# A change to a kernel

A Trainium2 kernel in raw Bass. Each change is traced through the code before it is run; then its result is given, and at the end why.

## The inputs

From the reference program:

~~~python
D_MODEL = 1024
BATCH = 1
SEQ = 512
DEPTH = 1
D_MIX = D_MODEL
CONV_CH = D_MIX // 2
CONV_K = 31
SB_HEADS = 8
SB_HEAD_DIM = (D_MIX - CONV_CH) // SB_HEADS
SB_WIDTH = SB_HEADS * SB_HEAD_DIM
BLOCK_Q = 128
MEM_LEN = 256
MEM_HEADS = 4
MEM_HEAD_DIM = D_MODEL // MEM_HEADS
D_FF = ((8 * D_MODEL // 3 + 127) // 128) * 128
FFN_K = 3
IN_WIDTH = 2 * CONV_CH + 3 * SB_WIDTH
DEEPNORM_ALPHA = (2.0 * DEPTH) ** 0.25
DEEPNORM_BETA = (8.0 * DEPTH) ** -0.25
LN_EPS = 1e-5
kernel_name = "hybrid_conformer_stickbreak_deepnorm_trunk"
_drawn_inputs = setup_inputs
def setup_inputs(seed: int = 0) -> dict:
    key = jax.random.key(seed)
    ks = jax.random.split(key, 32)
    nrm = lambda k, shape, s: jax.random.normal(k, shape, jnp.float32) * s
    gain = lambda k, n: 1.0 + 0.05 * jax.random.normal(k, (DEPTH, n), jnp.float32)
    bias = lambda k, n: 0.01 * jax.random.normal(k, (DEPTH, n), jnp.float32)
    col = jnp.arange(IN_WIDTH)
    v_scale = jnp.where(col >= 2 * CONV_CH + 2 * SB_WIDTH, DEEPNORM_BETA, 1.0).astype(jnp.float32)
    w_in = nrm(ks[2], (DEPTH, D_MODEL, IN_WIDTH), D_MODEL ** -0.5) * v_scale
    return {
        "x": nrm(ks[0], (BATCH, SEQ, D_MODEL), 1.0),
        "mem": nrm(ks[1], (BATCH, MEM_LEN, D_MODEL), 1.0),
        "w_in": w_in,
        "conv_w": nrm(ks[3], (DEPTH, CONV_K, CONV_CH), CONV_K ** -0.5),
        "conv_b": bias(ks[4], CONV_CH),
        "conv_ln_g": gain(ks[5], CONV_CH),
        "conv_ln_b": bias(ks[6], CONV_CH),
        "w_out": nrm(ks[7], (DEPTH, D_MIX, D_MODEL), D_MIX ** -0.5 * DEEPNORM_BETA),
        "ln1_g": gain(ks[8], D_MODEL),
        "ln1_b": bias(ks[9], D_MODEL),
        "mem_wq": nrm(ks[10], (DEPTH, D_MODEL, D_MODEL), D_MODEL ** -0.5),
        "mem_wk": nrm(ks[11], (DEPTH, D_MODEL, D_MODEL), D_MODEL ** -0.5),
        "mem_wv": nrm(ks[12], (DEPTH, D_MODEL, D_MODEL), D_MODEL ** -0.5 * DEEPNORM_BETA),
        "mem_wo": nrm(ks[13], (DEPTH, D_MODEL, D_MODEL), D_MODEL ** -0.5 * DEEPNORM_BETA),
        "ln2_g": gain(ks[14], D_MODEL),
        "ln2_b": bias(ks[15], D_MODEL),
        "ffn_up": nrm(ks[16], (DEPTH, D_MODEL, 2 * D_FF), D_MODEL ** -0.5),
        "ffn_conv_w": nrm(ks[17], (DEPTH, FFN_K, 2 * D_FF), FFN_K ** -0.5),
        "ffn_conv_b": bias(ks[18], 2 * D_FF),
        "ffn_down": nrm(ks[19], (DEPTH, D_FF, D_MODEL), D_FF ** -0.5 * DEEPNORM_BETA),
        "ln3_g": gain(ks[20], D_MODEL),
        "ln3_b": bias(ks[21], D_MODEL),
    }
def setup_inputs(seed=0):
    import zlib
    import numpy as np
    out = dict(_drawn_inputs(seed))
    spreads = {}
    factors = {'conv_b': 8.0,
     'conv_ln_g': 4.317,
     'conv_ln_b': 31.294,
     'ln1_b': 5.465,
     'ln2_b': 5.506,
     'ffn_conv_b': 8.0,
     'ln3_b': 5.509}
    for name, (base, spread) in spreads.items():
        noise = np.random.default_rng([zlib.crc32(name.encode()), seed]).standard_normal(out[name].shape)
        drawn = base * np.exp(spread * noise) if base else spread * noise
        out[name] = __import__('jax').numpy.asarray(drawn.astype(out[name].dtype))
    for name, factor in factors.items():
        out[name] = (out[name] * factor).astype(out[name].dtype)
    return out
~~~

## The kernel

This version passes the check below. Parts that the changes do not touch are left out, as marked.

~~~python
from contextlib import ExitStack
import concourse.bass as bass
from concourse import mybir
F32 = mybir.dt.float32
F32R = mybir.dt.float32r
U8 = mybir.dt.uint8
ALU = mybir.AluOpType
ACT = mybir.ActivationFunctionType
AX = mybir.AxisListType
P = 128
CLAMP = 40.0
NEG = -1.0e30
def decoder_layer(nc, x, mem, w_in, conv_w, conv_b, conv_ln_g, conv_ln_b, w_out, ln1_g, ln1_b,
                  mem_wq, mem_wk, mem_wv, mem_wo, ln2_g, ln2_b,
                  ffn_up, ffn_conv_w, ffn_conv_b, ffn_down, ln3_g, ln3_b, out):
    _, SEQ, D = x.shape
    MEM = mem.shape[1]
    CONV_K, CH = conv_w.shape[1], conv_w.shape[2]
    FK, FF2 = ffn_conv_w.shape[1], ffn_conv_w.shape[2]
    FF = FF2 // 2
    HEADS, HD = 8, (D - CH) // 8
    MHEADS = 4
# ... lines 23 to 25 left out
    KT = D // P
    TT = SEQ // P
    MT = MEM // P
    CT = CH // P
    FT = FF // P
# ... lines 31 to 33 left out
    UP = SEQ + PAD
    RING = 4
    AHEAD = RING - 1
# ... lines 37 to 46 left out
    U_V = len(units)
# ... lines 48 to 52 left out
    U_OUT = len(units)
# ... lines 54 to 58 left out
    U_MO = len(units)
# ... lines 60 to 67 left out
    with ExitStack() as ctx:
        def sem(name):
            return ctx.enter_context(nc.semaphore(name))
        SLAB = 207 * 1024
        SB0 = nc.lookup_mloc(ctx.enter_context(nc.sbuf_tensor("slab", [P, SLAB], U8))).addr
        at_ = [0]
        def place(name, shape, dt=F32, at=None):
            n = 4
            for s in shape[1:]:
                n *= s
            if at is None:
                at = at_[0]
                at_[0] += (n + 63) // 64 * 64
            assert at + n <= SLAB, (name, at, n)
            return nc.alloc_sbuf_tensor_at(name, shape, dt, offset=SB0 + at)
# ... lines 83 to 85 left out
        xres = place("xres", [P, TT, D])
        xt_at = at_[0]
        xt_hi = place("xt_hi", [P, KT, SEQ], F32R)
        xt_lo = place("xt_lo", [P, KT, SEQ], F32R)
        ident = place("ident", [P, P])
        avg = place("avg", [P, P])
        ident_r = place("ident_r", [P, P], F32R)
        negtri_r = place("negtri_r", [P, P], F32R)
        negone_r = place("negone_r", [P, P], F32R)
        hide_r = place("hide_r", [P, P], F32R)
# ... lines 96 to 101 stand in the diff
        lnvar = place("lnvar", [P, TT])
        rstd = place("rstd", [P, TT])
        cmx = place("cmx", [P, MHEADS, TT])
# ... lines 105 to 110 stand in the diff
        kT = place("kT", [P, HEADS // 2, SEQ], at=reg + 8 * KB)
        vtok = place("vtok", [P, TT, HEADS * HD], at=reg + 16 * KB)
        mix_hi = place("mix_hi", [P, KT, SEQ], F32R, at=reg + 24 * KB)
        mix_lo = place("mix_lo", [P, KT, SEQ], F32R, at=reg + 40 * KB)
        mt_hi = place("mt_hi", [P, KT, MEM], F32R, at=reg + 56 * KB)
        mt_lo = place("mt_lo", [P, KT, MEM], F32R, at=reg + 64 * KB)
        mkT = place("mkT", [P, KT, MEM], at=reg + 72 * KB)
        memtok = place("memtok", [P, MT, D], at=reg + 72 * KB)
        cacc = place("cacc", [P, CT, SEQ], at=reg + 80 * KB)
        upad = place("upad", [P, CT, UP], at=reg + 88 * KB)
        csq = place("csq", [P, CT, SEQ], at=reg + 88 * KB)
# ... lines 122 to 127 stand in the diff
        sig = place("sig", [P, SEQ], at=reg + 40 * KB)
        crstd = place("crstd", [P, SEQ], at=reg + 40 * KB)
        SW = 1280
        E = [place(f"E{i}", [P, SW], at=xt_at + 5 * KB * i) for i in range(2)]
# ... lines 132 to 137 stand in the diff
        prT = [place(f"prT{i}", [P, MT, SEQ], at=reg + (64 + 4 * i) * KB) for i in range(2)]
        g_hi = place("g_hi", [P, FT, SEQ], F32R, at=reg)
        g_lo = place("g_lo", [P, FT, SEQ], F32R, at=reg + 4 * FT * SEQ)
        f0 = reg + 8 * FT * SEQ
        yv = [place(f"yv{i}", [P, SEQ], at=f0 + 2 * KB * i) for i in range(2)]
        yg = [place(f"yg{i}", [P, SEQ], at=f0 + 2 * KB * (2 + i)) for i in range(2)]
        bank = [ctx.enter_context(nc.psum_tensor(f"bank{i}", [P, SEQ], F32)) for i in range(8)]
        pA = bank[0:2]
        pT = bank[2:6]
        pX = bank[6:8]
        x_loaded = [sem(f"x_loaded{t}") for t in range(TT)]
        mem_loaded = sem("mem_loaded")
        rows_loaded = sem("rows_loaded")
        ln_loaded = sem("ln_loaded")
        raw_loaded = [sem(f"raw_loaded{s}") for s in range(RING)]
        hi_made, lo_made, unit_used = sem("hi_made"), sem("lo_made"), sem("unit_used")
        consts_made, consts_round = sem("consts_made"), sem("consts_round")
        pad_zeroed = sem("pad_zeroed")
        tr_done, tr_hi, tr_lo = sem("tr_done"), sem("tr_hi"), sem("tr_lo")
        rows_turned, params_ready = sem("rows_turned"), sem("params_ready")
        tile_read = [sem("tile_read0"), sem("tile_read1")]
        sig_made, u_made = sem("sig_made"), sem("u_made")
        tap_done = sem("tap_done")
        v_done, v_read = sem("v_done"), sem("v_read")
        z_done, clamp_made, exp_made, ln_made = sem("z_done"), sem("clamp_made"), sem("exp_made"), sem("ln_made")
        sp_made, sphi_made, splo_made = sem("sp_made"), sem("sphi_made"), sem("splo_made")
        s_done, a_made = sem("s_done"), sem("a_made")
        pv_done, pv_hi, pv_lo = sem("pv_done"), sem("pv_hi"), sem("pv_lo")
        cmean_done, ccent_made, csq_made = sem("cmean_done"), sem("ccent_made"), sem("csq_made")
        cvar_done, cln_made, crstd_made = sem("cvar_done"), sem("cln_made"), sem("crstd_made")
        cnorm_made, cact_made, chi_made, clo_made = sem("cnorm_made"), sem("cact_made"), sem("chi_made"), sem("clo_made")
        cve_made = sem("cve_made")
# ... lines 170 to 175 stand in the diff
        ct_done, ct_read0, ct_read1 = sem("ct_done"), sem("ct_read0"), sem("ct_read1")
        co_done, co_hi, co_lo = sem("co_done"), sem("co_hi"), sem("co_lo")
        yv_made, yg_made = sem("yv_made"), sem("yg_made")
        tv1, tg1, tv2, tg2 = sem("tapv1"), sem("tapg1"), sem("tapv2"), sem("tapg2")
        silu_made, gm_made, ghi_made, glo_made = sem("silu_made"), sem("gm_made"), sem("ghi_made"), sem("glo_made")
        stored = sem("stored")
        J_QK, J_MK, J_MQ = 0, 2 * TT, 2 * TT + KT
        G_MEM, G_LN1, G_LN2 = 2 * TT, 2 * TT + 2 * MT, 4 * TT + 2 * MT
        def turn_bank(g):
            return pT[g - G_MEM] if G_MEM <= g < G_LN1 else pX[g % 2]
# ... lines 186 to 194 left out
        def _(sp):
            def load_unit(u):
                s = u % RING
                if u >= RING:
                    sp.wait_ge(lo_made, u - RING + 1)
                src, _ = units[u]
                k = src.shape[1]
                sp.dma_start(w_raw[s][:, :].rearrange("p (k n) -> p k n", k=k), src).then_inc(raw_loaded[s], 16)
            def load_ln(g, b):
                for i, v in enumerate((g, b)):
                    sp.dma_start(ln_gb[:, i, :], v[0:1, :].broadcast_to([P, D])).then_inc(ln_loaded, 16)
            for t in range(TT):
                sp.dma_start(xres[:, t, :], x[0, t * P:(t + 1) * P, :]).then_inc(x_loaded[t], 16)
            for u in range(NU):
                load_unit(u)
                if u == 1:
                    sp.dma_start(cw_rows[:, :], conv_w[0]).then_inc(rows_loaded, 16)
                    for i, v in enumerate((conv_b, conv_ln_g, conv_ln_b)):
# ... lines 213 to 222 stand in the diff
                    load_ln(ln2_g, ln2_b)
                if u == U_DN:
                    sp.wait_ge(ln_made2, 2 * TT)
                    load_ln(ln3_g, ln3_b)
            for t in range(TT):
                sp.wait_ge(ln_made2, 2 * TT + t + 1)
                sp.dma_start(out[0, t * P:(t + 1) * P, :], xres[:, t, :]).then_inc(stored, 16)
            sp.wait_ge(stored, 16 * TT)
        @block.gpsimd
        def _(pool):
            nc.gpsimd.memset(ident[:, :], 0.0).then_inc(consts_made, 1)
# ... lines 234 to 244 left out
            nc.gpsimd.memset(upad[:, :, 0:PAD], 0.0).then_inc(pad_zeroed, 1)
        @block.scalar
        def _(act):
            def convert(u):
                if u >= NU:
                    return
                s = u % RING
                act.wait_ge(raw_loaded[s], 16 * (u // RING + 1))
                if u >= RING:
                    act.wait_ge(unit_used, u - RING + 1)
                nc.scalar.copy(w_hi[s][:, :], w_raw[s][:, :]).then_inc(hi_made, 1)
            def turn_hi(g, dst, t):
                act.wait_ge(tr_done, g + 1)
                nc.scalar.copy(dst[:, 4 * (g % 2):4 * (g % 2) + 4, t * P:(t + 1) * P],
                               turn_bank(g)[:, :].rearrange("p (k n) -> p k n", k=4)).then_inc(tr_hi, 1)
            def tile(u, j, dst, scale=1.0):
                act.wait_ge(unit_used, u + 1)
                n = dst.shape[1]
# ... lines 263 to 275 stand in the diff
                act.wait_ge(unit_used, 2 * c + 1)
                if c:
                    act.wait_ge(u_made, c)
                nc.scalar.activation(sig[:, :], pA[0][:, :], ACT.Sigmoid).then_inc(sig_made, 1)
                convert(2 * c + 1 + AHEAD)
            for t in range(MT):
                for hf in range(2):
                    turn_hi(G_MEM + 2 * t + hf, mt_hi, t)
            act.wait_ge(consts_made, 8)
            for dst, src in ((ident_r, ident), (negtri_r, negtri), (negone_r, negone), (hide_r, hide)):
                nc.scalar.copy(dst[:, :], src[:, :]).then_inc(consts_round, 1)
# ... lines 287 to 291 left out
            for t in range(TT):
# ... lines 293 to 297 left out
                else:
                    act.wait_ge(unit_used, U_V + RING)
                nc.scalar.copy(vtok[:, t, :], pT[t][:, :]).then_inc(v_read, 1)
            def softplus_parts(h):
# ... lines 302 to 305 left out
                for b, (c0, w) in enumerate(BANKW):
                    act.wait_ge(exp_made, 3 * h + b + 1)
                    e = E[h % 2][:, c0:c0 + w]
                    nc.scalar.activation(e, e, ACT.Ln, bias=1.0).then_inc(ln_made, 1)
# ... lines 310 to 313 left out
            def head_out_hi(h):
                act.wait_ge(pv_done, h + 1)
                p0 = HD * (h % 2)
                nc.scalar.copy(mix_hi[p0:p0 + HD, CT + h // 2, :], pA[0][p0:p0 + HD, :]).then_inc(pv_hi, 1)
            nc.scalar.preload_act_table_set("natural_log_exp_and_others")
            for i in range(KT):
                convert(U_MK + i + AHEAD)
# ... lines 321 to 324 left out
                    softplus_parts(1)
            convert(U_MV0 + AHEAD)
            for h in range(HEADS):
# ... lines 328 to 345 stand in the diff
                                             bias=cp[:, 2 * CT + c:2 * CT + c + 1]).then_inc(cact_made, 1)
                    for c in range(CT):
                        act.wait_ge(cact_made, c + 1)
                        nc.scalar.copy(mix_hi[:, c, :], cacc[:, c, :]).then_inc(chi_made, 1)
# ... lines 350 to 355 left out
            def mem_values(hf, banks):
                act.wait_ge(unit_used, (U_MV0, U_MV1)[hf] + RING)
                for m in range(MT):
                    nc.scalar.copy(mvtok[:, m, hf * H:(hf + 1) * H], banks[m][:, :]).then_inc(mv_read, 1)
            mem_values(0, (pA[1], pX[0]))
            def ln_rstd(n):
                t = n % TT
                act.wait_ge(ve_made, n + 1)
                nc.scalar.activation(lnvar[:, t:t + 1], vareps[:, t:t + 1], ACT.Ln).then_inc(lv_made, 1)
# ... lines 365 to 372 stand in the diff
            ln_rstd(1)
            turn2(G_LN1, 0)
            ln_rstd(2)
            for u in range(3):
                convert(U_MV1 + u)
            turn2(G_LN1, 1)
            ln_rstd(3)
            turn2(G_LN1, 2)
            for u in range(3, 6):
                convert(U_MV1 + u)
            turn2(G_LN1, 3)
# ... lines 384 to 393 left out
            def cross_turn0(h):
                act.wait_ge(ct_done, MT * h + 1)
                if h >= 2:
                    act.wait_ge(co_done, 2 * (h - 1))
                nc.scalar.copy(prT[h % 2][:, 0, :], pX[0][:, :]).then_inc(ct_read0, 1)
            def cross_out_hi(h):
                for d in range(2):
                    act.wait_ge(co_done, 2 * h + d + 1)
                    nc.scalar.copy(mix_hi[:, 2 * h + d, :], pA[d][:, :]).then_inc(co_hi, 1)
            for i in range(KT):
                convert(U_MQ + i + AHEAD)
                tile(U_MQ + i, J_MQ + i, mqT[:, i, :], MHD ** -0.5)
                if i == 5:
# ... lines 407 to 416 stand in the diff
                convert(U_MO + RING + u)
            ln_rstd(TT + 0)
            ln_rstd(TT + 1)
            turn2(G_LN2, 0)
# ... lines 421 to 423 left out
            turn2(G_LN2, 1)
            ln_rstd(TT + 3)
            turn2(G_LN2, 2)
            turn2(G_LN2, 3)
# ... lines 428 to 430 left out
            for i in range(FT):
# ... lines 432 to 435 left out
                nc.scalar.activation(yv[i % 2][:, :], bank[2 * (i % 2)][:, :], ACT.Identity,
                                     scale=fp[:, FK - 1, i:i + 1], bias=fp[:, FK, i:i + 1]).then_inc(yv_made, 1)
                convert(U_UP + 2 * i + 1 + AHEAD)
                act.wait_ge(unit_used, U_UP + 2 * i + 2)
                nc.scalar.activation(yg[i % 2][:, :], bank[2 * (i % 2) + 1][:, :], ACT.Identity,
                                     scale=fp[:, FK - 1, FT + i:FT + i + 1], bias=fp[:, FK, FT + i:FT + i + 1]).then_inc(yg_made, 1)
# ... lines 442 to 451 left out
        def _(dve):
            def convert(u):
                if u >= NU:
                    return
                s = u % RING
                dve.wait_ge(hi_made, u + 1)
                nc.vector.tensor_tensor(w_lo[s][:, :], w_raw[s][:, :], w_hi[s][:, :].bitcast(F32),
                                        ALU.subtract).then_inc(lo_made, 1)
            def turn_lo(g, hi, lo, t):
                dve.wait_ge(tr_hi, g + 1)
                k0 = 4 * (g % 2)
# ... lines 463 to 487 stand in the diff
                if c:
                    conv_taps(6)
                convert(2 * c + 1 + AHEAD)
                dve.wait_ge(unit_used, 2 * c + 2)
                dve.wait_ge(sig_made, c + 1)
                nc.vector.tensor_tensor(upad[:, c, PAD:UP], pA[1][:, :], sig[:, :], ALU.mult).then_inc(u_made, 1)
                conv_taps(6)
            for t in range(MT):
                for hf in range(2):
                    turn_lo(G_MEM + 2 * t + hf, mt_hi, mt_lo, t)
            for i in range(8):
                convert(U_QK + i + AHEAD)
# ... lines 500 to 509 left out
            def softplus(h):
# ... lines 511 to 517 left out
                for b, (c0, w) in enumerate(BANKW):
                    dve.wait_ge(sphi_made, 3 * h + b + 1)
                    nc.vector.tensor_tensor(sp_lo[h % 2][:, c0:c0 + w], E[h % 2][:, c0:c0 + w],
                                            sp_hi[h % 2][:, c0:c0 + w].bitcast(F32), ALU.subtract).then_inc(splo_made, 1)
            def head_out_lo(h):
                dve.wait_ge(pv_hi, h + 1)
                p0 = HD * (h % 2)
                nc.vector.tensor_tensor(mix_lo[p0:p0 + HD, CT + h // 2, :], pA[0][p0:p0 + HD, :],
                                        mix_hi[p0:p0 + HD, CT + h // 2, :].bitcast(F32), ALU.subtract).then_inc(pv_lo, 1)
# ... lines 527 to 538 left out
            conv_taps(len(taps))
            convert(U_MV0 + AHEAD)
            for h in range(HEADS):
                if h:
# ... lines 543 to 560 stand in the diff
                                                ALU.subtract).then_inc(clo_made, 1)
                if h + 2 < HEADS:
                    softplus(h + 2)
# ... lines 564 to 568 left out
            def residual(n, hf):
                t = n % TT
                half = 2 * (n // TT) + hf
                idx = half * TT + t
                if t < TT - 1:
# ... lines 574 to 593 stand in the diff
                dve.wait_ge(rs_made, n + 1)
# ... lines 595 to 616 stand in the diff
            turn2(G_LN1, 3)
            convert(U_MV1 + 6)
            def cross_max(h):
                for i in range(2):
                    dve.wait_ge(cs_done, 2 * h + i + 1)
                    ins = nc.vector.tensor_reduce(cmx[:, h, 2 * i:2 * i + 2],
                                                  pT[2 * (h % 2) + i][:, :].rearrange("p (t m) -> p t m", t=2),
                                                  AX.X, ALU.max, negate=True)
                ins.then_inc(cmax_made, 1)
            def cross_norm(h):
# ... lines 627 to 629 left out
                for t in range(TT):
                    nc.vector.tensor_scalar(pr[h % 2][:, t, :], pr[h % 2][:, t, :], crec[:, h, t:t + 1], None,
                                            ALU.mult).then_inc(cp_made, 1)
            def cross_turn1(h):
                dve.wait_ge(ct_done, MT * h + 2)
                if h >= 2:
                    dve.wait_ge(co_done, 2 * (h - 1))
                nc.vector.tensor_copy(prT[h % 2][:, 1, :], pX[1][:, :]).then_inc(ct_read1, 1)
            def cross_out_lo(h):
                for d in range(2):
                    dve.wait_ge(co_hi, 2 * h + d + 1)
                    nc.vector.tensor_tensor(mix_lo[:, 2 * h + d, :], pA[d][:, :], mix_hi[:, 2 * h + d, :].bitcast(F32),
# ... lines 642 to 657 stand in the diff
            for t in range(TT - 1):
                residual(TT + t, 0)
            for u in range(3):
# ... lines 661 to 674 stand in the diff
                back = FK - 1 - tap
                dve.wait_ge(ready, n + 1)
                nc.vector.scalar_tensor_tensor(y[:, back:SEQ], ps[:, 0:SEQ - back], fp[:, tap, col:col + 1],
                                               y[:, back:SEQ], ALU.mult, ALU.add).then_inc(signal, 1)
            def ffn_gate(i):
                b = i % 2
                dve.wait_ge(silu_made, i + 1)
                nc.vector.tensor_tensor(yv[b][:, :], yv[b][:, :], yg[b][:, :], ALU.mult).then_inc(gm_made, 1)
# ... lines 683 to 685 left out
                nc.vector.tensor_tensor(g_lo[:, i, :], yv[b][:, :], g_hi[:, i, :].bitcast(F32),
                                        ALU.subtract).then_inc(glo_made, 1)
            for i in range(FT):
                b = i % 2
                convert(U_UP + 2 * i + AHEAD)
                ffn_tap(yv[b], bank[2 * b], 1, i, yv_made, i, tv1)
                convert(U_UP + 2 * i + 1 + AHEAD)
                ffn_tap(yg[b], bank[2 * b + 1], 1, FT + i, yg_made, i, tg1)
                ffn_tap(yv[b], bank[2 * b], 0, i, tv1, i, tv2)
# ... lines 695 to 700 stand in the diff
            for u in range(U_DN + RING, U_DN + DN_HALF + RING - last):
                convert(u)
            for t in range(TT - 1):
                residual(2 * TT + t, 0)
            for u in range(U_DN + DN_HALF + RING - last, U_DN + DN_HALF + RING - 1):
                convert(u)
            residual(3 * TT - 1, 0)
# ... lines 708 to 714 stand in the diff
                if g >= 2 and not G_MEM <= g < G_LN1:
                    pe.wait_ge(tr_lo, g - 1)
                for k in range(4):
                    c0 = (4 * (g % 2) + k) * P
# ... lines 719 to 725 stand in the diff
                if hi is mt_hi:
                    t1 = MEM
                dst, hi, lo = dst[:, t0:t1], hi[:, :, t0:t1], lo[:, :, t0:t1]
                s = u % RING
                pe.wait_ge(lo_made, u + 1)
                for k in range(KT):
# ... lines 732 to 734 left out
                    ins = nc.tensor.matmul(dst, wl, hi[:, k, :], start=False, stop=(k == KT - 1))
                return ins
# ... lines 737 to 740 left out
            def tok_part(u, dst, hi, lo, t, k0, first, last):
                s = u % RING
                pe.wait_ge(lo_made, u + 1)
                for kk in range(2):
# ... lines 745 to 748 left out
                    ins = nc.tensor.matmul(dst, xl, wh, start=False, stop=(last and kk == 1))
                return ins
            def tok_tile(u0, n, t, dst, hi, lo, k0, first, last, done, parts=None):
                for r in range(n):
                    if parts:
                        pe.wait_ge(*parts[r])
                    ins = tok_part(u0 + r, dst, hi, lo, t, k0 + 2 * r, first and r == 0, last and r == n - 1)
                    if t == TT - 1:
                        ins.then_inc(unit_used, 1)
                if t < TT - 1 and last:
                    ins.then_inc(done, 1)
            def tok_half(u0, half, t, hi, lo, parts=None):
                if half % 2:
                    pe.wait_ge(tok_read, TT * (half - 1) + t + 1)
                tok_tile(u0, RING, t, pT[t][:, :], hi, lo, 0, True, True, tok_done, parts)
            pe.wait_ge(consts_made, 8)
            for t in range(TT):
# ... lines 766 to 776 stand in the diff
            ins.then_inc(rows_turned, 1)
            pe.wait_ge(tr_lo, 2 * TT)
            for c in range(CT):
                if c:
                    pe.wait_ge(sig_made, c)
                t_tile(2 * c, pA[0], xt_hi, xt_lo).then_inc(unit_used, 1)
                if c:
# ... lines 784 to 790 stand in the diff
            for i in range(2 * TT):
                if i < 2:
                    pe.wait_ge((sig_made, u_made)[i], CT)
                t_proj(U_QK + i, J_QK + i, xt_hi, xt_lo)
            def scores(h):
                p0 = HD * (h % 2)
                for j in (0, 1, 3, 2):
                    b, c0, _ = SEG[j]
                    n = SEQ - j * P
                    nc.tensor.matmul(zbank(h, b)[:, c0:c0 + n], kT[p0:p0 + HD, h // 2, j * P:(j + 1) * P],
                                     qT[p0:p0 + HD, h // 2, j * P:SEQ], start=(j != 3), stop=False,
                                     skip_group_check=True)
                for j in (0, 1, 3, 2):
                    b, c0, _ = SEG[j]
                    ins = nc.tensor.matmul(zbank(h, b)[:, c0:c0 + P], ident_r[:, :], hide_r[:, :], start=False,
                                           stop=True, skip_group_check=True)
                    if j != 1:
                        ins.then_inc(z_done, 1)
            def sums(h):
                pe.wait_ge(splo_made, 3 * (h + 1))
                for j in (0, 1, 3, 2):
                    b, c0, _ = SEG[j]
                    for jj in range(j, TT):
# ... lines 814 to 818 left out
                        ins = nc.tensor.matmul(o, w[:, :], sp_lo[h % 2][:, s0:s0 + n], start=False, stop=True,
                                               skip_group_check=True)
                    if j != 1:
                        ins.then_inc(s_done, 1)
            def head_out(h):
# ... lines 824 to 827 left out
                for j in range(TT):
                    s0, n = SEG[j][2], SEQ - j * P
                    ins = nc.tensor.matmul(pA[0][p0:p0 + HD, j * P:SEQ], vtok[:, j, h * HD:(h + 1) * HD],
                                           A[h % 2][:, s0:s0 + n], start=(j == 0), stop=(j == TT - 1),
                                           skip_group_check=True)
                ins.then_inc(pv_done, 1)
            def conv_average(src, done):
                for c in range(CT):
                    ins = nc.tensor.matmul(pA[1][:, :], avg[:, :], src[:, c, :], start=(c == 0), stop=(c == CT - 1))
                ins.then_inc(done, 1)
            pe.wait_ge(tr_lo, G_LN1)
# ... lines 839 to 850 left out
            def mem_value(u0, r, banks):
                for m in range(MT):
                    ins = tok_part(u0 + r, banks[m][:, :], mt_hi, mt_lo, m, 2 * r, r == 0, r == RING - 1)
                ins.then_inc(unit_used, 1)
            for b in range(2):
                pe.wait_ge(tile_read[b], J_MQ // 2)
            for h in range(HEADS):
# ... lines 858 to 867 stand in the diff
                    pe.wait_ge(a_made, 3 * (h + 1))
                    scores(h + 2)
            banks = (pA[1], pX[0])
# ... lines 871 to 877 left out
            for t in range(TT):
                tok_half(U_OUT, 0, t, mix_hi, mix_lo, parts if t == 0 else None)
# ... lines 880 to 891 left out
            def cross_scores(h):
                if h >= 2:
                    pe.wait_ge(cexp_made, TT * (h - 1))
                for t in range(TT):
                    for d in range(2):
                        k = 2 * h + d
                        ins = nc.tensor.matmul(pT[2 * (h % 2) + t // 2][:, MEM * (t % 2):MEM * (t % 2) + MEM],
                                               mqT[:, k, t * P:(t + 1) * P], mkT[:, k, :],
                                               start=(d == 0), stop=(d == 1))
                    if t % 2:
# ... lines 902 to 907 stand in the diff
                                                  ident[:, :])
                    ins.then_inc(ct_done, 1)
            def cross_out(h):
                pe.wait_ge(ct_read0, h + 1)
                pe.wait_ge(ct_read1, h + 1)
                for d in range(2):
# ... lines 914 to 916 left out
                    for m in range(MT):
                        ins = nc.tensor.matmul(pA[d][:, :], mvtok[:, m, c0:c0 + P], prT[h % 2][:, m, :],
                                               start=(m == 0), stop=(m == MT - 1))
                    ins.then_inc(co_done, 1)
            pe.wait_ge(tr_lo, G_LN2)
            pe.wait_ge(mv_read, 2 * MT)
            for i in range(KT):
                t_proj(U_MQ + i, J_MQ + i, xt_hi, xt_lo)
                if i in (3, 5):
                    pe.wait_ge(tile_read[1], (J_MQ + i - 1) // 2)
                    pe.wait_ge(tile_read[0], (J_MQ + i - 1) // 2)
# ... lines 928 to 937 stand in the diff
            for t in range(TT - 1):
                tok_half(U_MO + RING, 3, t, mix_hi, mix_lo)
            turn2(G_LN2, 0, TT)
            tok_half(U_MO + RING, 3, TT - 1, mix_hi, mix_lo)
            turn2(G_LN2, 1, TT + 1)
            turn2(G_LN2, 2, TT + 2)
            cut = (TT - 1) * P
            pe.wait_ge(tr_lo, G_LN2 + 2 * (TT - 1))
            t_tile(U_UP, bank[0], xt_hi, xt_lo, 0, cut)
            t_tile(U_UP + 1, bank[1], xt_hi, xt_lo, 0, cut)
            turn2(G_LN2, 3, TT + 3)
            pe.wait_ge(tr_lo, G_LN2 + 2 * TT)
            t_tile(U_UP, bank[0], xt_hi, xt_lo, cut, SEQ).then_inc(unit_used, 1)
            t_tile(U_UP + 1, bank[1], xt_hi, xt_lo, cut, SEQ).then_inc(unit_used, 1)
            for i in range(1, FT):
                if i >= 2:
                    pe.wait_ge(tv2, i - 1)
                t_tile(U_UP + 2 * i, bank[2 * (i % 2)], xt_hi, xt_lo).then_inc(unit_used, 1)
                if i >= 2:
                    pe.wait_ge(tg2, i - 1)
                t_tile(U_UP + 2 * i + 1, bank[2 * (i % 2) + 1], xt_hi, xt_lo).then_inc(unit_used, 1)
# ... lines 959 to 987 left out
~~~

## The check

Each version is built for the chip and then run in the instruction-level simulator with its race detector on. The run must end, and the outputs must be finite and agree with the reference within bounds. A version can fail by a data race, a semaphore race, a deadlock, NaN or inf, wrong values, a read of memory that it has not written, or a refusal by the build. The simulator fills memory that was never written with NaN and refuses most reads of bytes that still belong to an earlier tile.

## Change 1, to the kernel above

~~~diff
--- before.py
+++ after.py
@@ -96,6 +96,7 @@
         cw = place("cw", [P, CT, CONV_K])
         cp = place("cp", [P, 3 * CT])
         fp = place("fp", [P, FK + 1, 2 * FT])
+        lp = place("lp", [P, 4, KT])
         stats = place("stats", [P, TT, 12])
         mv = place("mv", [P, TT, 2])
         vareps = place("vareps", [P, TT])
@@ -105,6 +106,7 @@
         csum = place("csum", [P, MHEADS, TT])
         crec = place("crec", [P, MHEADS, TT])
         ln_gb = place("ln_gb", [P, 2, D])
+        codd = nc.alloc_sbuf_tensor_at("codd", [P, SEQ], F32, offset=SB0 + at_[0] - 4 * 2 * D)
         reg = at_[0]
         KB = 1024
         qT = place("qT", [P, HEADS // 2, SEQ], at=reg)
@@ -122,6 +124,7 @@
         cw_rows = place("cw_rows", [CONV_K, CH], at=reg + 24 * KB)
         cp_rows = place("cp_rows", [3 * CT, P], at=reg + 27 * KB)
         fp_rows = place("fp_rows", [2 * FT, FK + 1, P], at=reg + 28 * KB)
+        lp_rows = place("lp_rows", [4 * KT, P], at=reg + 31 * KB)
         negtri = place("negtri", [P, P], at=reg + 44 * KB)
         negone = place("negone", [P, P], at=reg + 45 * KB)
         hide = place("hide", [P, P], at=reg + 46 * KB)
@@ -132,6 +135,7 @@
         sp_lo = [place(f"sp_lo{i}", [P, SW], F32R, at=xt_at + 5 * KB * i) for i in range(2)]
         sp_hi = [place(f"sp_hi{i}", [P, SW], F32R, at=xt_at + 5 * KB * (2 + i)) for i in range(2)]
         A = [place(f"A{i}", [P, SW], at=xt_at + 5 * KB * (4 + i)) for i in range(2)]
+        xaff = [place(f"xaff{i}", [P, 4, P], at=reg + (80 + 2 * i) * KB) for i in range(2)]
         mvtok = place("mvtok", [P, MT, D], at=reg)
         mqT = place("mqT", [P, KT, SEQ], at=reg + 8 * KB)
         pr = [place(f"pr{i}", [P, TT, MEM], at=reg + (56 + 4 * i) * KB) for i in range(2)]
@@ -170,6 +174,7 @@
         tok_done, tok_read = sem("tok_done"), sem("tok_read")
         st_made, ag_made, ve_made, lv_made, rs_made = sem("st_made"), sem("ag_made"), sem("ve_made"), sem("lv_made"), sem("rs_made")
         gain_made, ln_made2 = sem("gain_made"), sem("ln_done")
+        norm_made, aff_made = sem("norm_made"), sem("aff_made")
         mv_read = sem("mv_read")
         cs_done, cmax_made, cexp_made = sem("cs_done"), sem("cmax_made"), sem("cexp_made")
         crec_made, cp_made = sem("crec_made"), sem("cprob_made")
@@ -213,10 +218,14 @@
                         sp.dma_start(cp_rows[i * CT:(i + 1) * CT, :],
                                      v[0].rearrange("(c p) -> c p", p=P)).then_inc(rows_loaded, 16)
                     sp.dma_start(fp_rows[:, 0:FK, :], ffn_conv_w[0].rearrange("k (c p) -> c k p", p=P)).then_inc(rows_loaded, 16)
+                    for i, v in enumerate((ln1_g, ln1_b, ln2_g, ln2_b)):
+                        sp.dma_start(lp_rows[i * KT:(i + 1) * KT, :],
+                                     v[0].rearrange("(c p) -> c p", p=P)).then_inc(rows_loaded, 16)
                     sp.dma_start(fp_rows[:, FK, :], ffn_conv_b[0].rearrange("(c p) -> c p", p=P)).then_inc(rows_loaded, 16)
                 if u == RING - 1:
                     sp.dma_start(memtok[:, :, :], mem[0].rearrange("(t p) d -> p t d", p=P)).then_inc(mem_loaded, 16)
-                if u == U_V:
+                if u == U_OUT:
+                    sp.wait_ge(tap_done, CT * (CONV_K + 1))
                     load_ln(ln1_g, ln1_b)
                 if u == U_MO:
                     sp.wait_ge(ln_made2, TT)
@@ -263,13 +272,16 @@
                 nc.scalar.activation(dst, pA[j % 2][:, 0:n], ACT.Copy, scale=scale).then_inc(tile_read[j % 2], 1)
             nc.scalar.preload_act_table_set("sigmoid_and_others")
             for t in range(TT):
+                if t == TT - 1:
+                    convert(0)
                 for hf in range(2):
                     turn_hi(2 * t + hf, xt_hi, t)
-            for u in range(AHEAD):
+            for u in range(1, AHEAD):
                 convert(u)
             act.wait_ge(rows_turned, 1)
             nc.scalar.copy(cw[:, :, :], pT[0][:, 0:CT * CONV_K].rearrange("p (c k) -> p c k", c=CT)).then_inc(params_ready, 1)
             nc.scalar.copy(cp[:, :], pT[1][:, 0:3 * CT]).then_inc(params_ready, 1)
+            nc.scalar.copy(lp[:, :, :], pT[1][:, P:P + 4 * KT].rearrange("p (i k) -> p i k", i=4)).then_inc(params_ready, 1)
             nc.scalar.copy(fp[:, :, :], pT[2][:, 0:(FK + 1) * 2 * FT].rearrange("p (k c) -> p k c", k=FK + 1)).then_inc(params_ready, 1)
             for c in range(CT):
                 convert(2 * c + AHEAD)
@@ -328,18 +340,18 @@
                 weights_of(h)
                 if h:
                     head_out_hi(h - 1)
-                if h == 3:
+                if h == 2:
                     for c in range(CT):
                         act.wait_ge(ccent_made, c + 1)
                         nc.scalar.activation(csq[:, c, :], cacc[:, c, :], ACT.Square).then_inc(csq_made, 1)
-                if h == 5:
+                if h == 4:
                     act.wait_ge(cve_made, 1)
                     nc.scalar.activation(crstd[:, :], crstd[:, :], ACT.Ln).then_inc(cln_made, 1)
                     act.wait_ge(cln_made, 1)
                     nc.scalar.activation(crstd[:, :], crstd[:, :], ACT.Exp, scale=-0.5).then_inc(crstd_made, 1)
                 if h + 2 < HEADS:
                     softplus_parts(h + 2)
-                if h == 6:
+                if h == 5:
                     for c in range(CT):
                         act.wait_ge(cnorm_made, c + 1)
                         nc.scalar.activation(cacc[:, c, :], cacc[:, c, :], ACT.Silu, scale=cp[:, CT + c:CT + c + 1],
@@ -365,8 +377,20 @@
                 act.wait_ge(lv_made, n + 1)
                 nc.scalar.activation(rstd[:, t:t + 1], lnvar[:, t:t + 1], ACT.Exp, scale=-0.5).then_inc(rs_made, 1)
             def turn2(g0, t):
-                turn_hi(g0 + 2 * t, xt_hi, t)
-                turn_hi(g0 + 2 * t + 1, xt_hi, t)
+                layer = 0 if g0 == G_LN1 else 1
+                for hf in range(2):
+                    g = g0 + 2 * t + hf
+                    n = g - G_LN1
+                    act.wait_ge(tr_done, g + 1)
+                    if n >= 2:
+                        act.wait_ge(tr_lo, g - 1)
+                    for k in range(4):
+                        c = 4 * hf + k
+                        ins = nc.scalar.activation(xaff[n % 2][:, k, :], turn_bank(g)[:, k * P:(k + 1) * P], ACT.Identity,
+                                                   scale=lp[:, 2 * layer, c:c + 1], bias=lp[:, 2 * layer + 1, c:c + 1])
+                    ins.then_inc(aff_made, 1)
+                    act.wait_ge(aff_made, n + 1)
+                    nc.scalar.copy(xt_hi[:, 4 * hf:4 * hf + 4, t * P:(t + 1) * P], xaff[n % 2][:, :, :]).then_inc(tr_hi, 1)
             for u in range(4):
                 convert(U_OUT + RING + u)
             ln_rstd(0)
@@ -407,10 +431,12 @@
                     cross_exp(0)
                 if i == 7:
                     cross_exp(1)
+            cross_turn0(0)
             for h in range(MHEADS):
-                cross_turn0(h)
                 if h + 2 < MHEADS:
                     cross_exp(h + 2)
+                if h + 1 < MHEADS:
+                    cross_turn0(h + 1)
                 cross_out_hi(h)
             convert(U_MO + AHEAD)
             for u in range(4):
@@ -463,25 +489,33 @@
                 nc.vector.tensor_tensor(lo[:, k0:k0 + 4, t * P:(t + 1) * P],
                                         turn_bank(g)[:, :].rearrange("p (k n) -> p k n", k=4),
                                         hi[:, k0:k0 + 4, t * P:(t + 1) * P].bitcast(F32), ALU.subtract).then_inc(tr_lo, 1)
-            taps = [(c, j) for c in range(CT) for j in range(CONV_K)]
+            taps = [(c, j) for c in range(CT) for j in range(CONV_K + 1)]
             at = [0]
             def conv_taps(n):
                 for c, j in taps[at[0]:at[0] + n]:
-                    dve.wait_ge(u_made, c + 1)
-                    y, u, w = cacc[:, c, :], upad[:, c, j:j + SEQ], cw[:, c, j:j + 1]
-                    if at[0]:
-                        dve.wait_ge(tap_done, at[0])
+                    y = (cacc[:, c, :], codd[:, :])[j % 2]
                     if j == 0:
-                        nc.vector.tensor_scalar(y, u, w, cp[:, c:c + 1], ALU.mult, ALU.add).then_inc(tap_done, 1)
+                        dve.wait_ge(u_made, c + 1)
+                    if at[0] >= 2:
+                        dve.wait_ge(tap_done, at[0] - 1 if j < CONV_K else at[0])
+                    if j == CONV_K:
+                        ins = nc.vector.tensor_tensor(cacc[:, c, :], cacc[:, c, :], codd[:, :], ALU.add)
+                    elif j < 2:
+                        ins = nc.vector.tensor_scalar(y, upad[:, c, j:j + SEQ], cw[:, c, j:j + 1],
+                                                      (cp[:, c:c + 1], 0.0)[j], ALU.mult, ALU.add)
                     else:
-                        nc.vector.scalar_tensor_tensor(y, u, w, y, ALU.mult, ALU.add).then_inc(tap_done, 1)
+                        ins = nc.vector.scalar_tensor_tensor(y, upad[:, c, j:j + SEQ], cw[:, c, j:j + 1], y,
+                                                             ALU.mult, ALU.add)
+                    ins.then_inc(tap_done, 1)
                     at[0] += 1
             for t in range(TT):
+                if t == TT - 1:
+                    convert(0)
                 for hf in range(2):
                     turn_lo(2 * t + hf, xt_hi, xt_lo, t)
-            for u in range(AHEAD):
+            for u in range(1, AHEAD):
                 convert(u)
-            dve.wait_ge(params_ready, 3)
+            dve.wait_ge(params_ready, 4)
             dve.wait_ge(pad_zeroed, 1)
             for c in range(CT):
                 convert(2 * c + AHEAD)
@@ -543,18 +577,18 @@
                     head_out_lo(h - 1)
                 if h + 2 < HEADS:
                     scores_clamp(h + 2)
-                if h == 2:
+                if h == 1:
                     dve.wait_ge(cmean_done, 1)
                     for c in range(CT):
                         nc.vector.tensor_tensor(cacc[:, c, :], cacc[:, c, :], pA[1][:, :], ALU.subtract).then_inc(ccent_made, 1)
-                if h == 4:
+                if h == 3:
                     dve.wait_ge(cvar_done, 1)
                     nc.vector.tensor_scalar(crstd[:, :], pA[1][:, :], EPS, None, ALU.add).then_inc(cve_made, 1)
-                if h == 5:
+                if h == 4:
                     dve.wait_ge(crstd_made, 1)
                     for c in range(CT):
                         nc.vector.tensor_tensor(cacc[:, c, :], cacc[:, c, :], crstd[:, :], ALU.mult).then_inc(cnorm_made, 1)
-                if h == 7:
+                if h == 6:
                     for c in range(CT):
                         dve.wait_ge(chi_made, c + 1)
                         nc.vector.tensor_tensor(mix_lo[:, c, :], cacc[:, c, :], mix_hi[:, c, :].bitcast(F32),
@@ -574,20 +608,40 @@
                     dve.wait_ge(tok_done, (TT - 1) * half + t + 1)
                 else:
                     dve.wait_ge(unit_used, HALF_END[half])
+                if half and hf == 0:
+                    dve.wait_ge(ln_made2, TT * (n // TT - 1) + t + 1)
                 xs = xres[:, t, hf * H:(hf + 1) * H]
                 nc.vector.scalar_tensor_tensor(xs, xs, ALPHA, tok_bank(n // TT, t)[:, :], ALU.mult, ALU.add).then_inc(tok_read, 1)
                 dve.wait_ge(tok_read, idx + 1)
                 nc.vector.bn_stats(stats[:, t, 6 * hf:6 * hf + 6], xs).then_inc(st_made, 1)
                 return idx
-            def layer_norm(n):
+            def moments(n):
                 t = n % TT
                 idx = residual(n, 1)
                 dve.wait_ge(st_made, idx + 1)
                 nc.vector.bn_aggr(mv[:, t, :], stats[:, t, :]).then_inc(ag_made, 1)
                 dve.wait_ge(ag_made, n + 1)
                 nc.vector.tensor_scalar(vareps[:, t:t + 1], mv[:, t, 1:2], EPS, None, ALU.add).then_inc(ve_made, 1)
+            def normalize(n):
+                moments(n)
+                t = n % TT
+                dve.wait_ge(rs_made, n + 1)
+                nc.vector.tensor_scalar(xres[:, t, :], xres[:, t, :], mv[:, t, 0:1], rstd[:, t:t + 1],
+                                        ALU.subtract, ALU.mult).then_inc(norm_made, 1)
+            def gains(layer, t, i):
+                n = layer * TT + t
+                if i == 0:
+                    dve.wait_ge(tr_done, (G_LN1, G_LN2)[layer] + 2 * t + 2)
+                    dve.wait_ge(ln_loaded, 32 * (layer + 1))
+                    nc.vector.tensor_tensor(xres[:, t, :], xres[:, t, :], ln_gb[:, 0, :], ALU.mult).then_inc(gain_made, 1)
+                else:
+                    dve.wait_ge(gain_made, n + 1)
+                    nc.vector.tensor_tensor(xres[:, t, :], xres[:, t, :], ln_gb[:, 1, :], ALU.add).then_inc(ln_made2, 1)
+            def last_norm(n):
+                moments(n)
+                t = n % TT
                 if t == 0:
-                    dve.wait_ge(ln_loaded, 32 * (n // TT + 1))
+                    dve.wait_ge(ln_loaded, 32 * 3)
                 nc.vector.scalar_tensor_tensor(xres[:, t, :], xres[:, t, :], mv[:, t, 0:1], ln_gb[:, 0, :],
                                                ALU.subtract, ALU.mult).then_inc(gain_made, 1)
                 dve.wait_ge(gain_made, n + 1)
@@ -595,22 +649,27 @@
                 nc.vector.scalar_tensor_tensor(xres[:, t, :], xres[:, t, :], rstd[:, t:t + 1], ln_gb[:, 1, :],
                                                ALU.mult, ALU.add).then_inc(ln_made2, 1)
             def turn2(g0, t):
-                turn_lo(g0 + 2 * t, xt_hi, xt_lo, t)
-                turn_lo(g0 + 2 * t + 1, xt_hi, xt_lo, t)
+                for hf in range(2):
+                    g = g0 + 2 * t + hf
+                    dve.wait_ge(tr_hi, g + 1)
+                    k0 = 4 * hf
+                    nc.vector.tensor_tensor(xt_lo[:, k0:k0 + 4, t * P:(t + 1) * P], xaff[g % 2][:, :, :],
+                                            xt_hi[:, k0:k0 + 4, t * P:(t + 1) * P].bitcast(F32),
+                                            ALU.subtract).then_inc(tr_lo, 1)
             for t in range(TT - 1):
                 residual(t, 0)
             for u in range(3):
                 convert(U_OUT + RING + u)
             residual(TT - 1, 0)
             convert(U_OUT + RING + 3)
-            layer_norm(0)
-            layer_norm(1)
+            normalize(0)
+            normalize(1)
             turn2(G_LN1, 0)
-            layer_norm(2)
+            normalize(2)
             for u in range(3):
                 convert(U_MV1 + u)
             turn2(G_LN1, 1)
-            layer_norm(3)
+            normalize(3)
             turn2(G_LN1, 2)
             for u in range(3, 6):
                 convert(U_MV1 + u)
@@ -642,16 +701,20 @@
                                             ALU.subtract).then_inc(co_lo, 1)
             for i in range(KT):
                 convert(U_MQ + i + AHEAD)
+                gains(0, i // 2, i % 2)
                 if i == 4:
                     cross_max(0)
                 if i == 6:
                     cross_norm(0)
                     cross_max(1)
             cross_norm(1)
+            cross_turn1(0)
             for h in range(MHEADS):
-                cross_turn1(h)
                 if h + 2 < MHEADS:
                     cross_max(h + 2)
+                if h + 1 < MHEADS:
+                    cross_turn1(h + 1)
+                if h + 2 < MHEADS:
                     cross_norm(h + 2)
                 cross_out_lo(h)
             convert(U_MO + AHEAD)
@@ -661,14 +724,14 @@
                 convert(U_MO + RING + u)
             residual(2 * TT - 1, 0)
             convert(U_MO + RING + 3)
-            layer_norm(TT + 0)
-            layer_norm(TT + 1)
+            normalize(TT + 0)
+            normalize(TT + 1)
             turn2(G_LN2, 0)
-            layer_norm(TT + 2)
+            normalize(TT + 2)
             for u in range(3):
                 convert(U_UP + u)
             turn2(G_LN2, 1)
-            layer_norm(TT + 3)
+            normalize(TT + 3)
             turn2(G_LN2, 2)
             turn2(G_LN2, 3)
             def ffn_tap(y, ps, tap, col, ready, n, signal):
@@ -695,6 +758,8 @@
                 ffn_tap(yg[b], bank[2 * b + 1], 0, FT + i, tg1, i, tg2)
                 if i:
                     ffn_gate(i - 1)
+                if 1 <= i <= 2 * TT:
+                    gains(1, (i - 1) // 2, (i - 1) % 2)
             convert(U_DN + AHEAD)
             ffn_gate(FT - 1)
             last = DN_HALF % RING
@@ -708,7 +773,7 @@
             for u in range(U_DN + DN_HALF + RING - 1, NU):
                 convert(u)
             for t in range(TT):
-                layer_norm(2 * TT + t)
+                last_norm(2 * TT + t)
         @block.tensor
         def _(pe):
             def turn(g, src):
@@ -719,7 +784,7 @@
                     ins = nc.tensor.transpose(turn_bank(g)[:, k * P:(k + 1) * P], src[:, c0:c0 + P], ident[:, :])
                 ins.then_inc(tr_done, 1)
             def turn2(g0, t, n):
-                pe.wait_ge(ln_made2, n + 1)
+                pe.wait_ge(norm_made, n + 1)
                 turn(g0 + 2 * t, xres[:, t, :])
                 turn(g0 + 2 * t + 1, xres[:, t, :])
             def t_tile(u, dst, hi, lo, t0=0, t1=SEQ):
@@ -766,11 +831,12 @@
                 pe.wait_ge(x_loaded[t], 16)
                 turn(2 * t, xres[:, t, :])
                 turn(2 * t + 1, xres[:, t, :])
-            pe.wait_ge(rows_loaded, 16 * 6)
+            pe.wait_ge(rows_loaded, 16 * 10)
             for c in range(CT):
                 nc.tensor.transpose(pT[0][:, c * CONV_K:(c + 1) * CONV_K], cw_rows[:, c * P:(c + 1) * P],
                                     ident[0:CONV_K, 0:CONV_K])
             nc.tensor.transpose(pT[1][:, 0:3 * CT], cp_rows[:, :], ident[0:3 * CT, 0:3 * CT])
+            nc.tensor.transpose(pT[1][:, P:P + 4 * KT], lp_rows[:, :], ident[0:4 * KT, 0:4 * KT])
             for k in range(FK + 1):
                 ins = nc.tensor.transpose(pT[2][:, k * 2 * FT:(k + 1) * 2 * FT], fp_rows[:, k, :],
                                           ident[0:2 * FT, 0:2 * FT])
@@ -784,7 +850,7 @@
                     pe.wait_ge(u_made, c)
                 t_tile(2 * c + 1, pA[1], xt_hi, xt_lo).then_inc(unit_used, 1)
             pe.wait_ge(mem_loaded, 16)
-            pe.wait_ge(params_ready, 3)
+            pe.wait_ge(params_ready, 4)
             for t in range(MT):
                 turn(G_MEM + 2 * t, memtok[:, t, :])
                 turn(G_MEM + 2 * t + 1, memtok[:, t, :])
@@ -858,10 +924,10 @@
                 sums(h)
                 if h:
                     head_out(h - 1)
-                if h == 2:
-                    pe.wait_ge(tap_done, CT * CONV_K)
+                if h == 1:
+                    pe.wait_ge(tap_done, CT * (CONV_K + 1))
                     conv_average(cacc, cmean_done)
-                if h == 4:
+                if h == 3:
                     pe.wait_ge(csq_made, CT)
                     conv_average(csq, cvar_done)
                 if h + 2 < HEADS:
@@ -902,6 +968,9 @@
                         ins.then_inc(cs_done, 1)
             def cross_turn(h):
                 pe.wait_ge(cp_made, TT * (h + 1))
+                if h:
+                    pe.wait_ge(ct_read0, h)
+                    pe.wait_ge(ct_read1, h)
                 for m in range(MT):
                     for t in range(TT):
                         ins = nc.tensor.transpose(pX[m][:, t * P:(t + 1) * P], pr[h % 2][:, t, m * P:(m + 1) * P],
@@ -928,10 +997,12 @@
                     cross_scores(i // 2 - 1)
             for b in range(2):
                 pe.wait_ge(tile_read[b], (J_MQ + KT) // 2)
+            cross_turn(0)
             for h in range(MHEADS):
-                cross_turn(h)
                 if h + 2 < MHEADS:
                     cross_scores(h + 2)
+                if h + 1 < MHEADS:
+                    cross_turn(h + 1)
                 cross_out(h)
             for t in range(TT):
                 tok_half(U_MO, 2, t, mix_hi, mix_lo, [(co_lo, 2 * (r + 1)) for r in range(RING)] if t == 0 else None)
~~~

### Trace

1. The hunks in order.
- New SBUF: `lp` (4·8·4 = 128 bytes), `codd` (2 KiB over `ln_gb`), `lp_rows` at reg+31 KiB, and `xaff[0..1]` (2 KiB each) at reg+80 and reg+82 KiB.
- New semaphores: `norm_made`, `aff_made`.
- SP: four row loads on `rows_loaded`. The ln1 load moves from `U_V` to `U_OUT` behind a `tap_done` wait.
- ACT: `convert(0)` is earlier, `lp` is copied from `pT[1]`, conv LN steps come one head earlier, `turn2` applies gain and bias into `xaff`, and cross turns are reordered.
- DVE: taps split between `cacc` and `codd`. `layer_norm` becomes `normalize`, `gains` and `last_norm`. `turn2` reads `xaff`, gains go into the MQ and FFN loops, and cross turns are reordered.
- PE: `turn2` waits on `norm_made`, `rows_loaded` is 160, there is one more transpose, tap counts change, and cross turns are reordered with `ct_read` waits.

2. Sizes: TT = 4, KT = 8, CT = 4, FT = 22, RING = 4, AHEAD = 3. `fp_rows` holds 4·128·4 = 2048 bytes at reg+28 KiB, ending at reg+30 KiB. `lp_rows` spans 31 to 31.5 KiB. Nothing printed in the row area overlaps it; `mix_hi` covers it later, after `rows_turned`. The permanent growth is 128 bytes.

3. Row loads: `cw_rows` 1, `cp_rows` 3, `fp_rows` 2 and `lp_rows` 4 make 10, so 160 is the full count, and the wait covers every DMA in flight. The Trainium skill's DMA page says only the full increment means landed data, and here the full sum is awaited. `lp_rows` has 32 partitions, and its transpose lands in columns 128..159 of `pT[1]`, clear of columns 0..11. ACT reads after `rows_turned`, and `params_ready` rises to 4 in both waits. This closes.

4. Does `codd` collide with ln1 rows? `ln_gb` is 2·1024·4 = 8192 bytes, already a multiple of 64, so `codd` is the first half of `ln_gb[:, 0, :]`. There are 4·32 = 128 taps, and SP runs `sp.wait_ge(tap_done, CT * (CONV_K + 1))`, that is 128, before `load_ln(ln1_g, ln1_b)`. Can that stall SP for ever? DVE reaches `conv_taps(len(taps))` before `convert(U_MV0 + AHEAD)`, and U_MV0+3 = U_OUT−1 is already issued when SP waits. The taps need no later unit, so SP is released.

5. Tap chain: tap j waits `tap_done >= at[0] - 1`, which covers the tap two back on the same accumulator. The final add at j = 31 waits for all earlier taps. For c = 1, j = 0 (at = 32) the wait is 31, and it writes `cacc[:, 1]`. At j = 1 (at = 33) the wait is 32, so the add that read `codd` has finished. Closed.

6. `turn2` on ACT: n = g − G_LN1, and `xaff[n % 2]` is reused after `tr_lo >= g - 1`, which counts turn g−2. G_LN1 = 12 is even, so DVE's `xaff[g % 2]` names the same buffer. `aff_made` reaches n+1 before the copy. Closed.

7. Gains against transposes: `gains` at i = 0 waits `tr_done >= G + 2t + 2`, so PE has read `xres[:, t]` before it is scaled. The normalized value is visible to DVE through that same PE chain. The next residual waits on `ln_made2`. Closed.

8. `ln_made2` now rises only in `gains` and `last_norm`. Who waits on it, and when? SP has, after `load_unit(u)`:
`if u == U_MO:` / `sp.wait_ge(ln_made2, TT)`.
Only after 4 is reached does SP go on to `load_unit(U_MO + 1)`. Formerly the four increments came from `layer_norm(0..3)`, before the MQ loop.

9. Unit numbering must be fixed first. `hi_made` counts one per unit and DVE waits `u + 1`, so conversions run in unit order. The MQ loop converts U_MQ+3 up to U_MQ+7+3 = U_MQ+10, and the next call is `convert(U_MO + AHEAD)`, that is U_MO+3. Contiguity gives U_MO = U_MQ + 8, which matches KT = 8 MQ units.

10. DVE's MQ loop is `convert(U_MQ + i + AHEAD)` then `gains(0, i // 2, i % 2)`:
- i = 0: convert U_MQ+3, t = 0 multiply.
- i = 1: convert U_MQ+4, t = 0 add, `ln_made2` = 1.
- i = 3: `ln_made2` = 2.
- i = 5: convert U_MQ+8 = U_MO, `ln_made2` = 3. U_MO was loaded just before SP's wait.
- i = 6: convert U_MQ+9 = U_MO+1.
- i = 7: convert U_MO+2, and only then the fourth increment.

11. At i = 6 DVE waits `hi_made >= U_MO + 2`. ACT's `convert` for that unit first runs `act.wait_ge(raw_loaded[s], 16 * (u // RING + 1))`. That DMA sits behind SP's wait for `ln_made2 >= 4`, while the value is 3. The fourth increment sits behind DVE's i = 6 and i = 7 converts in DVE's own program. Does another engine or path raise `ln_made2`? `gains(1, ...)` and `last_norm` come later in the same DVE program, and no other increment is printed. Does another load supply the slot? `load_unit` is the only filler and SP issues it in order. The cycle SP → DVE → ACT → SP has no exit.

12. Remaining places. The wait at `U_DN` needs 8. `gains(1, ...)` reaches 8 at i = 8 of 22 FFN trips, converting units up to about U_UP+20, far before U_DN, so that one closes. The cross-turn order has PE waiting `ct_read0`/`ct_read1 >= h` before rewriting `pX`. ACT and DVE issue turn h+1 before `cross_out` results of h, and turns for h ≥ 2 need `co_done` of h−2 only, which is available. Closed.

13. Forecast: no data fault was found ahead of the MQ loop. The stall at unit U_MO+1 does not depend on schedule, because every engine's program order fixes it. SP holds at `ln_made2 >= 4`, ACT at `raw_loaded`, DVE at `hi_made`, and PE follows. The run is expected not to end.

Verdict before the run: it deadlocks (chance of passing: 3 in 100).

### Result

The version deadlocked.

~~~text
DeadlockException: Deadlock detected!
simulate(): machine quiescent with 6 timeline(s) still parked — deadlock:
  Core 0: SP waits for DVE, DVE waits for ACT, ACT waits for SP.
  Core 0: SP is stuck at I-251 (DMACopy, kernel.py:210): ln_done (Sem160) is 3 and must be >= 4. DVE I-2218 (TensorTensor, kernel.py:639) would add 1, but comes 11 instructions after I-2200, where DVE is stuck; 8 more instructions would add to it.
  Core 0: DVE is stuck at I-2200 (TensorTensor, kernel.py:484): hi_made (Sem111) is 53 and must be >= 54. ACT I-963 (TensorCopy, kernel.py:264) would add 1, but comes 1 instruction after I-962, where ACT is stuck; 72 more instructions would add to it.
  Core 0: ACT is stuck at I-962 (EventSemaphore, just before kernel.py:264): raw_loaded1 (Sem108) is 208 and must be >= 224. SP I-254 (DMACopy, kernel.py:207) would add 16, but comes 2 instructions after I-251, where SP is stuck; 18 more instructions would add to it.
  Core 0: PL is stuck at I-6817 (EventSemaphore, just after kernel.py:254): barrier_Pool_Activation_PE_DVE_SP_gather (Sem96) is 0 and must be >= 4. ACT I-6808 (Drain, just after kernel.py:378) would add 1, but comes 329 instructions after I-962, where ACT is stuck; 3 more instructions would add to it.
  Core 0: PE is stuck at I-4622 (EventSemaphore, just before kernel.py:976): tile_read0 (Sem122) is 11 and must be >= 12. ACT I-965 (Activation, kernel.py:272) would add 1, but comes 2 instructions after I-962, where ACT is stuck.
~~~

## Trying a fix

Step 11 found this cycle: SP waits `ln_done` 3 of 4, DVE waits `hi_made` 53 of 54, ACT waits `raw_loaded1` 208 of 224. One repair is to issue U_MO+1 and U_MO+2 before SP's wait, since step 10 puts both conversions before the fourth increment.

~~~diff
--- before.py
+++ after.py
@@ -228,5 +228,5 @@
                     sp.wait_ge(tap_done, CT * (CONV_K + 1))
                     load_ln(ln1_g, ln1_b)
-                if u == U_MO:
+                if u == U_MO + AHEAD:
                     sp.wait_ge(ln_made2, TT)
                     load_ln(ln2_g, ln2_b)
~~~

SP now issues U_MO+1 to U_MO+3 first. The last needs `lo_made` >= U_MO, reached by DVE's conversion of U_MO-1 at i = 4, so all eight gains can run. The ln2 rows still replace ln1 rows only after four increments and arrive without needing a later unit. No count or space changes. The U_DN wait closes. The remaining risk is a fault hidden in the cross turns, the FFN gains or the left-out lines, none of which ran to the end. Chance of passing: 89 in 100.

The patched version passed the check.

The pass confirms that the build, the race detector and the values accept the new place of SP's wait, cross turns and FFN gains included; the patched version was not run on a chip. The patch cures the fault and keeps the whole change. It gives up issuing the ln2 rows ahead of three unit loads. By the same count `if u == U_MO + 2:` would remove the cycle too; that version was not run. The wait at `U_DN` needs no mending.

## Why change 1 failed

SP issues its loads in program order, so no load behind a wait may be needed before the last increment that the wait awaits. Before the change, `layer_norm(0)` to `layer_norm(3)` made all four increments ahead of the MQ loop, and so needed no unit behind SP's wait. A chip would hang too: the Trainium skill's page on debugging hangs names unsatisfiable semaphore waits as a cause.

The trace in hindsight. The forecast was right; steps 8 to 11 decided it and hold. Step 9 inferred U_MO = U_MQ + 8 because the unit assignments are left out, and step 4 likewise took U_MV0+3 as U_OUT−1. The stalled counts agree with U_MO = 52, and SP getting past the `tap_done` wait settles that step 4's stall does not occur. Step 13's remark that PE follows matches PE parked on `tile_read0`. Step 12's wait at `U_DN` was not reached in the failing run; the patched version passed with it.

To carry over. When a change moves semaphore increments later, past work that consumes streamed loads, check every in-order load queue that waits on that semaphore: the loads behind the wait must not be needed before the last increment it awaits.
